# A change to a kernel

A Trainium2 kernel in Tile. Each change is traced through the code before it is run; then its result is given, and at the end why.

## The inputs

From the reference program:

~~~python
D_MODEL = 1024
BATCH = 1
SEQ = 512
DEPTH = 1
PLE_DIM = 256
D_FF = 2816
C_CONV = D_MODEL
CONV_WIDTH = 31
HEAD_DIM = 128
HEADS_PER_GROUP = 4
GROUPS = ((128, 1), (512, 4), (2048, 16))
N_GROUPS = len(GROUPS)
N_HEADS = HEADS_PER_GROUP * N_GROUPS
ATTN_W = N_HEADS * HEAD_DIM
ATTN_OUT_W = HEADS_PER_GROUP * HEAD_DIM
Q_BLOCK = 128
ROPE_THETA = 10000.0
EPS = 1e-6
NEG = -1e30
IN_SPLITS = (2 * C_CONV, ATTN_W, ATTN_W, ATTN_W, 2 * D_MODEL)
IN_W = sum(IN_SPLITS)
kernel_name = "hybrid_gated_conv_dilated_attn_block"
_drawn_inputs = setup_inputs
def setup_inputs(seed: int = 0) -> dict:
    key = jax.random.key(seed)
    ks = iter(jax.random.split(key, 32))
    f32 = jnp.float32
    def w(shape, fan_in, scale=1.0):
        return jax.random.normal(next(ks), shape, f32) * (scale * fan_in ** -0.5)
    def gain(shape):
        return 1.0 + 0.02 * jax.random.normal(next(ks), shape, f32)
    def bias(shape):
        return 0.02 * jax.random.normal(next(ks), shape, f32)
    x = jax.random.normal(next(ks), (BATCH, SEQ, D_MODEL), f32)
    p = jax.random.normal(next(ks), (DEPTH, BATCH, SEQ, PLE_DIM), f32)
    positions = jnp.broadcast_to(jnp.arange(SEQ, dtype=jnp.int32)[None], (BATCH, SEQ))
    L = DEPTH
    return {
        "x": x, "p": p, "positions": positions,
        "g_ffn1": gain((L, D_MODEL)),
        "w_ffn1_gate": w((L, D_MODEL, D_FF), D_MODEL),
        "w_ffn1_up": w((L, D_MODEL, D_FF), D_MODEL),
        "w_ffn1_down": w((L, D_FF, D_MODEL), D_FF),
        "g_mix": gain((L, D_MODEL)),
        "w_in": w((L, D_MODEL, IN_W), D_MODEL),
        "w_dw": w((L, CONV_WIDTH, C_CONV), CONV_WIDTH),
        "b_dw": bias((L, C_CONV)),
        "g_conv_ln": gain((L, C_CONV)),
        "b_conv_ln": bias((L, C_CONV)),
        "w_conv_out": w((L, C_CONV, D_MODEL), C_CONV),
        "w_attn_out": w((L, ATTN_OUT_W, D_MODEL), ATTN_OUT_W),
        "w_mix_out": w((L, D_MODEL, D_MODEL), D_MODEL),
        "g_ffn2": gain((L, D_MODEL)),
        "w_ffn2_gate": w((L, D_MODEL, D_FF), D_MODEL),
        "w_ffn2_up": w((L, D_MODEL, D_FF), D_MODEL),
        "w_ffn2_down": w((L, D_FF, D_MODEL), D_FF),
        "g_ple": gain((L, D_MODEL)),
        "w_ple_gate": w((L, D_MODEL, D_MODEL), D_MODEL),
        "w_ple_proj": w((L, PLE_DIM, D_MODEL), PLE_DIM),
        "g_final": gain((D_MODEL,)),
    }
def setup_inputs(seed=0):
    import zlib
    import numpy as np
    out = dict(_drawn_inputs(seed))
    spreads = {}
    factors = {'g_ffn1': 6.951,
     'g_mix': 7.745,
     'b_dw': 39.76,
     'g_conv_ln': 190.581,
     'b_conv_ln': 184.285,
     'g_ffn2': 29.745,
     'g_ple': 200.0,
     'g_final': 22.633,
     'w_ple_gate': 17.519,
     'p': 3.375,
     'w_ple_proj': 3.372}
    for name, (base, spread) in spreads.items():
        noise = np.random.default_rng([zlib.crc32(name.encode()), seed]).standard_normal(out[name].shape)
        drawn = base * np.exp(spread * noise) if base else spread * noise
        out[name] = __import__('jax').numpy.asarray(drawn.astype(out[name].dtype))
    for name, factor in factors.items():
        out[name] = (out[name] * factor).astype(out[name].dtype)
    return out
~~~

## The kernel

This version passes the check below.

~~~python
import math
from contextlib import ExitStack
import numpy as np
import concourse.bass as bass
import concourse.tile as tile
from concourse import mybir
from concourse._compat import with_exitstack
F32 = mybir.dt.float32
F32R = mybir.dt.float32r
I32 = mybir.dt.int32
AF = mybir.ActivationFunctionType
OP = mybir.AluOpType
AX = mybir.AxisListType
PSUM = bass.MemoryType.PSUM
P = 128
S = 512
D = 1024
DF = 2816
KD = D // P
KF = DF // P
NB = S // P
HD = 128
NSLOT = 4
NG = 3
TAPS = 31
EPS = 1e-6
NEG = -1e30
ISQ = HD ** -0.5
DILATIONS = (1, 4, 16)
V_G1, V_GM, V_G2, V_GP, V_GF, V_BDW, V_GLN, V_BLN = (8 * i for i in range(8))
V_DW = 64
NVEC = 64 + KD * TAPS
C_M0, C_M1, C_M2, C_FREQ = 0, 256, 768, 1280
NCST = 1281
MAGIC = float(0x5F3759DF)
NT = 74
SLAB = 1024
RAW, SPLIT = 3, 3
AHEAD = 2
POOLED = ("win", "v", "ao")
N_GLU, N_QK, N_V, N_GATE = 7, (1, 1, 1, 1, 1, 0), (0, 1, 1, 1), 7
def _pieces():
    rest, out = 2.0 * math.pi, []
    for _ in range(3):
        e = math.floor(math.log2(rest)) - 11
        p = math.floor(rest / 2.0 ** e) * 2.0 ** e
        out.append(p)
        rest -= p
    return out
TWO_PI = _pieces()
ROUND = 12582912.0
def slab_order():
    out = []
    for m in range(KF):
        out += [("g1", m), ("u1", m)]
    out += [("d1", m, j) for m in range(KD) for j in range(3)]
    for c in range(KD):
        out += [("win", 8 + c), ("win", c)]
    for s in range(NSLOT):
        for g in range(NG):
            out += [("win", 16 + 4 * g + s), ("win", 28 + 4 * g + s)]
        out += [("v", s, j) for j in range(4)]
    out += [("win", 48 + m) for m in range(KD)]
    out += [("win", 40 + m) for m in range(KD)]
    out += [("ao", j) for j in range(4)]
    out += [("co", m) for m in range(KD)]
    out += [("mx", m) for m in range(KD)]
    for m in range(KF):
        out += [("g2", m), ("u2", m)]
    out += [("d2", m, j) for m in range(KD) for j in range(3)]
    out += [("pT",), ("pp", 0), ("pp", 1)]
    out += [("pg", m) for m in range(KD)]
    return out
@with_exitstack
def block_kernel(ctx: ExitStack, tc: tile.TileContext, a, out):
    nc = tc.nc
    V, A, PE, G = nc.vector, nc.scalar, nc.tensor, nc.gpsimd
    const = ctx.enter_context(tc.tile_pool(name="const", bufs=1))
    act = ctx.enter_context(tc.tile_pool(name="act", bufs=1))
    wts = ctx.enter_context(tc.tile_pool(name="wts", bufs=1))
    small = ctx.enter_context(tc.tile_pool(name="small", bufs=1))
    psum = ctx.enter_context(tc.tile_pool(name="psum", bufs=1, space=PSUM))
    ctx.enter_context(tc.manual_schedule())
    count = [0]
    def name(n):
        count[0] += 1
        return f"{n}_{count[0]}"
    def T(n, dt=F32, w=S):
        return act.tile([P, w], dt, name=name(n), tag="t", bufs=NT)
    def bank(n="ps"):
        return psum.tile([P, S], F32, name=name(n), tag="ps", bufs=6)
    def tiny(n, w):
        return small.tile([P, w], F32, name=name(n), tag=f"tiny{w}", bufs=10)
    order = slab_order()
    state = {"load": 0, "split": 0, "use": 0}
    raws, halves = {}, {}
    def source(key):
        kind = key[0]
        if kind in ("d1", "d2"):
            lo, hi = ((0, 1024), (1024, 1920), (1920, 2816))[key[2]]
            return a["w_ffn%s_down" % kind[1]][key[1], :, lo:hi]
        if kind == "v":
            return a["w_v"][key[1], key[2]]
        if kind == "pT":
            return a["pT"]
        n = {"g1": "w_ffn1_gate", "u1": "w_ffn1_up", "g2": "w_ffn2_gate", "u2": "w_ffn2_up", "win": "w_in",
             "ao": "w_attn_out", "co": "w_conv_out", "mx": "w_mix_out", "pg": "w_ple_gate", "pp": "w_ple_proj"}[kind]
        return a[n][key[1]]
    def raw_tile():
        return wts.tile([P, SLAB], F32, name=name("wr"), tag="wr", bufs=RAW)
    def split_tiles():
        return (wts.tile([P, SLAB], F32R, name=name("wh"), tag="wh", bufs=SPLIT),
                wts.tile([P, SLAB], F32R, name=name("wl"), tag="wl", bufs=SPLIT))
    def load_one():
        i = state["load"]
        src = source(order[i])
        w = src.shape[-1]
        r = raw_tile()
        nc.sync.dma_start(r[:, :w], src)
        raws[i] = (r, w)
        state["load"] = i + 1
    def split_one():
        i = state["split"]
        r, w = raws.pop(i)
        kind = order[i][0]
        if kind == "pg":
            hs, ls = [], []
            for c in range(2):
                h, l = split(r[:, c * S:(c + 1) * S], "pgw")
                hs.append(h)
                ls.append(l)
            halves[i] = (hs, ls)
        else:
            h, l = split_tiles()
            A.activation(h[:, :w], r[:, :w], AF.Copy)
            if kind in POOLED:
                for c in range(0, w, w // 2):
                    G.tensor_sub(l[:, c:c + w // 2], r[:, c:c + w // 2], h[:, c:c + w // 2].bitcast(F32))
            else:
                V.tensor_sub(l[:, :w], r[:, :w], h[:, :w].bitcast(F32))
            halves[i] = (h, l)
        state["split"] = i + 1
    def slab(key):
        i = state["use"]
        assert order[i] == key, (order[i], key)
        state["use"] = i + 1
        while state["split"] <= min(i + AHEAD, len(order) - 1):
            while state["load"] <= state["split"]:
                load_one()
            split_one()
        while state["load"] < min(state["split"] + RAW, len(order)):
            load_one()
        return halves.pop(i)
    def mm3(ps, wh, wl, xh, xl, start, stop):
        PE.matmul(ps, wh, xh, start=start, stop=False)
        PE.matmul(ps, wh, xl, start=False, stop=False)
        PE.matmul(ps, wl, xh, start=False, stop=stop)
    def unit(ps, key, xs, start=True, stop=True, at=0):
        h, l = slab(key)
        for k, (xh, xl) in enumerate(xs):
            c = slice((at + k) * P, (at + k + 1) * P)
            mm3(ps, h[:, c], l[:, c], xh, xl, start and k == 0, stop and k == len(xs) - 1)
    def split(src, n, scale=None, w=S):
        h, l = T(n + "h", F32R), T(n + "l", F32R)
        hh, ll = h[:, :w], l[:, :w]
        if scale is None:
            A.activation(hh, src, AF.Copy)
            V.tensor_sub(ll, src, hh.bitcast(F32))
        else:
            A.activation(hh, src, AF.Copy, scale=scale)
            V.scalar_tensor_tensor(ll, src, scale, hh.bitcast(F32), op0=OP.mult, op1=OP.subtract)
        return hh, ll
    gains = const.tile([P, V_DW], F32, name="gains")
    taps = const.tile([P, KD * TAPS], F32, name="taps")
    ident = const.tile([P, P], F32, name="ident")
    cst = const.tile([P, NCST], F32, name="cst")
    one = const.tile([P, P], F32, name="one")
    mean = const.tile([P, P], F32, name="mean")
    warm = const.tile([P, 1], F32, name="warm")
    V.memset(one, 1.0)
    V.memset(mean, 1.0 / D)
    A.activation(warm, mean[:, 0:1], AF.Silu)
    def gain(v, c):
        return gains[:, v + c:v + c + 1]
    def begin():
        rs_ = [raw_tile() for _ in range(2)]
        hl = [split_tiles() for _ in range(2)]
        x = [T("x") for _ in range(KD)]
        xs = []
        def piece(i, j):
            c = slice(j * S, (j + 1) * S)
            nc.sync.dma_start(rs_[i][:, c], source(order[i])[:, c])
        def part(i, j):
            c = slice(j * S, (j + 1) * S)
            A.activation(hl[i][0][:, c], rs_[i][:, c], AF.Copy)
            V.tensor_sub(hl[i][1][:, c], rs_[i][:, c], hl[i][0][:, c].bitcast(F32))
        piece(0, 0)
        nc.sync.dma_start(gains, a["vec"][:, :V_DW])
        nc.sync.dma_start(x[0], a["xT"][0])
        piece(1, 0)
        for c in range(1, 4):
            nc.sync.dma_start(x[c], a["xT"][c])
        piece(0, 1)
        piece(1, 1)
        for c in range(4, KD):
            nc.sync.dma_start(x[c], a["xT"][c])
        nc.sync.dma_start(ident, a["eye"])
        state["load"] = state["split"] = 2
        load_one()
        nc.sync.dma_start(cst, a["cst"])
        nc.sync.dma_start(taps, a["vec"][:, V_DW:])
        part(0, 0)
        for c in range(KD):
            xs.append(split(x[c], "xs", gain(V_G1, c)))
            if c == 0:
                part(1, 0)
            if c == 2:
                part(0, 1)
                part(1, 1)
        halves[0], halves[1] = hl
        return x, xs
    class Norm:
        def __init__(self):
            self.acc = self.last = None
        def add(self, t):
            sq = T("sq")[:, :t.shape[-1]]
            A.activation(sq, t, AF.Square)
            self.flush()
            self.last = sq
        def flush(self):
            if self.acc is None:
                self.acc, self.last = self.last, None
            elif self.last is not None:
                V.tensor_add(self.acc, self.acc, self.last)
                self.last = None
        def by_token(self, lo=0, hi=NB, more=()):
            self.flush()
            p = bank("ss")
            n = hi - lo
            for b in range(lo, hi):
                z = p[:, b - lo:b - lo + 1]
                c = slice((b - lo) * P, (b - lo + 1) * P)
                every = [self.acc] + list(more)
                for i, q in enumerate(every):
                    PE.matmul(z, q[:, c], mean[:, 0:1], start=i == 0, stop=i == len(every) - 1)
            m, y, t = (small.tile([P, NB], F32, name=name(q), tag="nt" + q, bufs=2) for q in "myt")
            m, y, t = m[:, :n], y[:, :n], t[:, :n]
            V.tensor_scalar(m, p[:, :n], EPS, None, op0=OP.add)
            V.tensor_scalar(t.bitcast(I32), m.bitcast(I32), 1, None, op0=OP.logical_shift_right)
            V.tensor_scalar(y.bitcast(I32), t.bitcast(I32), -1.0, MAGIC, op0=OP.mult, op1=OP.add)
            for _ in range(3):
                V.tensor_mul(t, m, y)
                V.scalar_tensor_tensor(t, t, -0.5, y, op0=OP.mult, op1=OP.mult)
                V.scalar_tensor_tensor(y, t, 1.5, y, op0=OP.add, op1=OP.mult)
            self.r = y
            return y
        def spread(self):
            d = T("diag")
            for b in range(NB):
                V.tensor_scalar(d[:, b * P:(b + 1) * P], ident, self.r[:, b:b + 1], None, op0=OP.mult)
            p = bank("R")
            PE.matmul(p, one, d, start=True, stop=True)
            return p
        def on_all(self):
            p, R = self.spread(), T("R")
            A.activation(R, p, AF.Copy)
            return R
    def ffn(n, xs, norm, resid, after, first=False):
        R = None
        hid = []
        for m in range(KF):
            pg, pu = bank("pg"), bank("pu")
            tg, tu = T("tg"), T("tu")
            if first and m == 0:
                ga, ua = slab(("g" + n, m)), slab(("u" + n, m))
                for k, (xh, xl) in enumerate(xs):
                    c = slice(k * P, (k + 1) * P)
                    mm3(pg, ga[0][:, c], ga[1][:, c], xh, xl, k == 0, k == KD - 1)
                    mm3(pu, ua[0][:, c], ua[1][:, c], xh, xl, k == 0, k == KD - 1)
                norm.by_token()
                held = pg, pu, tg, tu
                continue
            unit(pg, ("g" + n, m), xs)
            if first and m == 1:
                R = norm.on_all()
                pg_, pu_, tg_, tu_ = held
                held = None
                V.tensor_mul(tg_, pg_, R)
                A.activation(tg_, tg_, AF.Silu)
                V.tensor_mul(tu_, pu_, R)
                V.tensor_mul(tu_, tu_, tg_)
                hid.append(split(tu_, "hid"))
                pg_ = pu_ = tg_ = tu_ = None
            elif m == 0:
                norm.by_token()
            if R is not None:
                V.tensor_mul(tg, pg, R)
                A.activation(tg, tg, AF.Silu)
            unit(pu, ("u" + n, m), xs)
            if R is None:
                R = norm.on_all()
                V.tensor_mul(tg, pg, R)
                A.activation(tg, tg, AF.Silu)
            V.tensor_mul(tu, pu, R)
            V.tensor_mul(tu, tu, tg)
            hid.append(split(tu, "hid"))
        xs.clear()
        for m in range(KD):
            p = bank("pd")
            for j, (k0, k1) in enumerate(((0, 8), (8, 15), (15, 22))):
                unit(p, ("d" + n, m, j), hid[k0:k1], start=j == 0, stop=j == 2)
                background(1)
            V.scalar_tensor_tensor(resid[m], p, 0.5, resid[m], op0=OP.mult, op1=OP.add)
            after(m)
    def into(v, xs, norm, resid):
        def after(m):
            xs.append(split(resid[m], "xs", gain(v, m)))
            norm.add(resid[m])
            if m == KD - 1:
                norm.flush()
        return after
    bg = []
    def background(n):
        for _ in range(min(n, len(bg))):
            bg.pop(0)()
    tabs = {}
    def tables():
        ip = act.tile([P, S], I32, name="ipos", tag="t", bufs=NT)
        nc.sync.dma_start(ip, bass.AP(tensor=a["positions"].tensor, offset=a["positions"].offset, ap=[[0, P], [1, S]]))
        ang, n, nh, nl = T("ang"), T("n"), T("nh", F32R), T("nl")
        sin, cos = T("sin"), T("cos")
        tabs["sin"], tabs["cos"] = sin, cos
        def do(f, *p, **q):
            bg.append(lambda: f(*p, **q))
        def turns():
            do(V.tensor_scalar, n, ang, 1.0 / (2.0 * math.pi), ROUND, op0=OP.mult, op1=OP.add)
            do(V.tensor_scalar, n, n, -ROUND, None, op0=OP.add)
        do(V.tensor_copy, ang, ip)
        do(V.tensor_scalar, ang, ang, cst[:, C_FREQ:C_FREQ + 1], None, op0=OP.mult)
        turns()
        do(V.tensor_copy, nh, n)
        do(V.tensor_sub, nl, n, nh.bitcast(F32))
        for c in TWO_PI:
            do(V.scalar_tensor_tensor, ang, nh.bitcast(F32), -c, ang, op0=OP.mult, op1=OP.add)
            do(V.scalar_tensor_tensor, ang, nl, -c, ang, op0=OP.mult, op1=OP.add)
        turns()
        for c in TWO_PI:
            do(V.scalar_tensor_tensor, ang, n, -c, ang, op0=OP.mult, op1=OP.add)
        do(V.tensor_scalar, ang, ang, 3.1415925, -3.1415925, op0=OP.min, op1=OP.max)
        def end():
            A.activation(sin, ang, AF.Sin)
            V.scalar_tensor_tensor(n, ang, -1.0, ang, op0=OP.mult, op1=OP.max)
            V.tensor_scalar(n, n, -1.0, math.pi / 2, op0=OP.mult, op1=OP.add)
            A.activation(cos, n, AF.Sin)
            V.tensor_scalar(sin[0:64], sin[0:64], -1.0, None, op0=OP.mult)
        bg.append(end)
    x, xs = begin()
    norm = Norm()
    for c in range(KD):
        norm.add(x[c])
    norm.flush()
    h = x
    us, unorm = [], Norm()
    nxt = into(V_GM, us, unorm, h)
    def after1(m):
        nxt(m)
        if m == 0:
            tables()
    ffn("1", xs, norm, h, after1, first=True)
    background(len(bg))
    conv = {}
    summed = []
    def conv_start(cs, glus):
        accs = []
        for c, g in zip(cs, glus):
            acc = psum.tile([P, S], F32, name=name("acc"), tag="cv", bufs=2)
            accs.append(acc)
            w = taps[:, c * TAPS + 30:c * TAPS + 31]
            bg.append(lambda acc=acc, g=g, w=w, c=c: V.tensor_scalar(
                acc, g, w, gain(V_BDW, c), op0=OP.mult, op1=OP.add))
        for s in range(1, TAPS):
            for c, g, acc in zip(cs, glus, accs):
                w = taps[:, c * TAPS + 30 - s:c * TAPS + 31 - s]
                bg.append(lambda acc=acc, g=g, w=w, s=s: V.scalar_tensor_tensor(
                    acc[:, s:], g[:, :S - s], w, acc[:, s:], op0=OP.mult, op1=OP.add))
        def end(c, acc):
            t = T("cv")
            A.activation(t, acc, AF.Copy)
            conv[c] = t
            if not summed:
                summed.append(T("csum"))
                V.tensor_copy(summed[0], acc)
            else:
                V.tensor_add(summed[0], summed[0], acc)
        for c, acc in zip(cs, accs):
            bg.append(lambda c=c, acc=acc: end(c, acc))
    R, glus = None, []
    for c in range(KD):
        p1, p2 = bank("pb"), bank("pa")
        tg, g_ = T("gg"), T("glu")
        unit(p1, ("win", 8 + c), us)
        if R is None:
            rcol = unorm.by_token()
        else:
            V.tensor_mul(tg, p1, R)
            A.activation(tg, tg, AF.Sigmoid)
            background(N_GLU)
        unit(p2, ("win", c), us)
        if R is None:
            R = unorm.on_all()
            V.tensor_mul(tg, p1, R)
            A.activation(tg, tg, AF.Sigmoid)
        V.tensor_mul(g_, p2, R)
        V.tensor_mul(g_, g_, tg)
        if c == 0:
            rc, rs = tabs["cos"], tabs["sin"]
            V.tensor_mul(rc, rc, R)
            V.tensor_mul(rs, rs, R)
        background(N_GLU)
        glus.append(g_)
        if c % 2:
            conv_start((c - 1, c), glus)
            glus = []
    tg = g_ = None
    def rotary(p, n, extra):
        sw, t = T("sw"), T("rot")
        A.activation(sw[0:64], p[64:128], AF.Copy)
        A.activation(sw[64:128], p[0:64], AF.Copy)
        V.tensor_mul(t, p, rc)
        background(1)
        V.tensor_mul(sw, sw, rs)
        background(1)
        V.tensor_add(t, t, sw)
        h, l = T(n + "h", F32R), T(n + "l", F32R)
        A.activation(h, t, AF.Copy)
        background(extra)
        V.tensor_sub(l, t, h.bitcast(F32))
        return h, l
    oT = []
    def width(g, b):
        return P * (min(b + 1, 2) if g == 0 else b + 1)
    def at(g, b):
        return sum(width(x_, b) for x_ in range(g))
    def blocks(g, kb):
        return range(kb, min(kb + 2, NB) if g == 0 else NB)
    parts = [[(1, 0, 0)], [(1, 1, 0), (1, 3, 384)], [(2, 0, 0)], [(2, 1, 0), (2, 3, 384)],
             [(1, 2, 0), (2, 2, 256)], [(0, 0, 0), (0, 1, 256)], [(0, 2, 0), (0, 3, 256)]]
    class Attention:
        def __init__(self, q, k):
            self.q, self.k = q, k
            self.sc, self.mx, self.den, self.pt = {}, {}, {}, {}
        def score(self, b, g):
            if g == 0:
                self.sc[b] = small.tile([P, at(NG, b)], F32, name=name("sc"), tag=f"sc{b}", bufs=1)
                self.mx[b] = tiny("mx", NG)
            w = width(g, b)
            k0 = (b + 1) * P - w
            p = bank("sc")
            mm3(p[:, :w], self.q[g][0][:, b * P:(b + 1) * P], self.q[g][1][:, b * P:(b + 1) * P],
                self.k[g][0][:, k0:k0 + w], self.k[g][1][:, k0:k0 + w], True, True)
            m0 = (C_M1, C_M2)[g - 1] + S - w if g else C_M0 + 2 * P - w
            V.tensor_tensor_reduce(out=self.sc[b][:, at(g, b):at(g, b) + w], in0=p[:, :w], in1=cst[:, m0:m0 + w], op0=OP.add,
                                   op1=OP.max, scale=1.0, scalar=-3.0e38, accum_out=self.mx[b][:, g:g + 1])
        def soft(self, b):
            nm, den, t = tiny("nm", 1), tiny("den", 1), self.sc[b]
            V.tensor_reduce(nm, self.mx.pop(b), AX.X, OP.max, negate=True)
            V.tensor_scalar(nm, nm, ISQ, None, op0=OP.mult)
            A.activation(t, t, AF.Exp, bias=nm, scale=ISQ, accum_out=den)
            self.den[b] = den
        def scale(self, b):
            den = self.den.pop(b)
            V.reciprocal(den, den)
            A.activation(self.sc[b], self.sc[b], AF.Copy, scale=den)
        def turn(self, i):
            p = bank("pt")
            w = 0
            for g, kb, off in parts[i]:
                for b in blocks(g, kb):
                    c = at(g, b) + P * (kb - (max(b - 1, 0) if g == 0 else 0))
                    PE.transpose(p[:, off + (b - kb) * P:off + (b - kb + 1) * P], self.sc[b][:, c:c + P], ident)
                w = off + len(blocks(g, kb)) * P
            self.pt[i] = split(p[:, :w], "pt", w=w)
        def values(self, i):
            if i == 0:
                self.po = bank("po")
            pt = self.pt.pop(i)
            for j, (g, kb, off) in enumerate(parts[i]):
                w = len(blocks(g, kb)) * P
                vh, vl = self.v[kb]
                c = slice(g * HD, (g + 1) * HD)
                ph, pl = (z[:, off:off + w] for z in pt)
                mm3(self.po[:, kb * P:kb * P + w], vh[:, c], vl[:, c], ph, pl, i == 0, i == 6 and j == 1)
            if i == 6:
                oT.append(split(self.po, "oT"))
                self.po = self.v = self.sc = None
        def step(self, n):
            for i in ((), (), (0, 1), (2, 3), (4, 5), (6,))[n]:
                self.values(i)
            for i in ((), (0, 1), (2, 3), (4, 5), (6,), ())[n]:
                self.turn(i)
    SCORES = ((3, 0), (3, 1), (2, 0), (2, 1), (3, 2), (2, 2), (1, 0), (1, 1), (1, 2), (0, 0), (0, 1), (0, 2))
    before = None
    for s in range(NSLOT):
        q, k = [], []
        n = 0
        for g in range(NG):
            for base, dst in ((16, q), (28, k)):
                p = bank("pq")
                unit(p, ("win", base + 4 * g + s), us)
                if before is not None:
                    before.step(n)
                dst.append(rotary(p, "qk", N_QK[n]))
                p = None
                n += 1
        now = Attention(q, k)
        q = k = before = None
        pv = [bank("pv") for _ in range(NB)]
        todo, late = list(SCORES), []
        for j in range(4):
            wh, wl = slab(("v", s, j))
            for b in range(NB):
                for kk in range(2):
                    c = slice(kk * 384, (kk + 1) * 384)
                    xh, xl = (z[:, b * P:(b + 1) * P] for z in us[2 * j + kk])
                    first_, last_ = j == 0 and kk == 0, j == 3 and kk == 1
                    PE.matmul(pv[b][:, :384], xh, wh[:, c], start=first_, stop=False)
                    PE.matmul(pv[b][:, :384], xh, wl[:, c], start=False, stop=False)
                    PE.matmul(pv[b][:, :384], xl, wh[:, c], start=False, stop=last_)
                if 3 <= NB * j + b < 15:
                    qb, g = todo.pop(0)
                    now.score(qb, g)
                    if late:
                        now.scale(late.pop(0))
                    if g == 2:
                        now.soft(qb)
                        late.append(qb)
                background(N_V[j])
        wh = wl = None
        now.q = now.k = None
        now.scale(late.pop())
        now.v = [split(pv[b][:, :384], "v", rcol[:, b:b + 1], w=384) for b in range(NB)]
        pv = None
        before, now = now, None
    sg, cv = {}, []
    ln = Norm()
    lead = {}
    def center(cs):
        for c in cs:
            V.tensor_sub(conv[c], conv[c], lead["mean"])
            ln.add(conv[c])
    def normal(cs):
        for c in cs:
            V.tensor_mul(conv[c], conv[c], lead["R"])
    def swish(cs):
        for c in cs:
            A.activation(conv[c], conv[c], AF.Silu, bias=gain(V_BLN, c), scale=gain(V_GLN, c))
            cv.append(split(conv.pop(c), "cv"))
    def average():
        lead["mean"] = p = bank("pm")
        PE.matmul(p, mean, summed[0], start=True, stop=True)
    def root():
        lead.pop("mean")
        ln.by_token()
    def spread():
        lead["R"] = ln.spread()
    def both(f, p, g, q):
        return lambda: (f(p), g(q))
    lns = [lambda: None, average, lambda: center((0, 1, 2, 3)), lambda: center((4, 5, 6, 7)), lambda: ln.flush(), root,
           spread, lambda: normal((0, 1, 2)), both(normal, (3, 4, 5), swish, (0, 1, 2)),
           both(normal, (6, 7), swish, (3, 4, 5)), lambda: (lead.clear(), swish((6, 7)))]
    def side(n):
        if not bg:
            if lns:
                lns.pop(0)()
        else:
            background(n)
    n = 0
    for base in (48, 40):
        for m in range(KD):
            p = bank("pg")
            unit(p, ("win", base + m), us)
            t = T("sg")
            V.tensor_mul(t, p, R)
            A.activation(t, t, AF.Sigmoid)
            sg[base, m] = t
            if n < 6:
                before.step(n)
            n += 1
            side(N_GATE)
    before = None
    us.clear()
    background(len(bg))
    for j in range(4):
        wh, wl = slab(("ao", j))
        for i in range(2):
            m = 2 * j + i
            p = bank("pb")
            for kk in range(4):
                c = slice((4 * i + kk) * P, (4 * i + kk + 1) * P)
                mm3(p, wh[:, c], wl[:, c], oT[kk][0], oT[kk][1], kk == 0, kk == 3)
            V.tensor_mul(sg[48, m], sg[48, m], p)
        side(0)
    oT.clear()
    while lns:
        side(0)
    mg = []
    for m in range(KD):
        p = bank("py")
        unit(p, ("co", m), cv)
        t = sg.pop((40, m))
        V.tensor_mul(t, t, p)
        V.tensor_add(t, t, sg.pop((48, m)))
        mg.append(split(t, "mg"))
    cv.clear()
    xs, norm = [], Norm()
    nxt2 = into(V_G2, xs, norm, h)
    for m in range(KD):
        p = bank("px")
        unit(p, ("mx", m), mg)
        V.tensor_add(h[m], h[m], p)
        nxt2(m)
    mg.clear()
    gs, gnorm = [], Norm()
    ffn("2", xs, norm, h, into(V_GP, gs, gnorm, h))
    pTh, pTl = slab(("pT",))
    pp = []
    for j in range(2):
        wh, wl = slab(("pp", j))
        for i in range(4):
            p = bank("pp")
            for kk in range(2):
                c = slice((2 * i + kk) * P, (2 * i + kk + 1) * P)
                z = slice(kk * S, (kk + 1) * S)
                mm3(p, wh[:, c], wl[:, c], pTh[:, z], pTl[:, z], kk == 0, kk == 1)
            t = T("pp")
            A.activation(t, p, AF.Copy)
            pp.append(t)
        if j == 0:
            gnorm.by_token()
    Rg = gnorm.on_all()
    pTh = pTl = wh = wl = None
    H = S // 2
    kept = []
    fin = []
    def turn_out(half, m):
        for b in range(2):
            if m % 4 == 0:
                fin[half][b].append(bank("py"))
            PE.transpose(fin[half][b][m // 4][:, (m % 4) * P:(m % 4 + 1) * P], hg[half][m][:, b * P:(b + 1) * P], ident)
    def put_out(half, r):
        for b in range(2):
            for c in range(2):
                y = T("y")
                if c:
                    A.activation(y, fin[half][b][c], AF.Copy, scale=r[:, b:b + 1])
                else:
                    V.tensor_scalar(y, fin[half][b][c], r[:, b:b + 1], None, op0=OP.mult)
                t0 = (2 * half + b) * P
                nc.sync.dma_start(out[t0:t0 + P, c * S:(c + 1) * S], y)
    hg = [[], []]
    fnorm = [Norm(), Norm()]
    steps = {}
    def gate(half, m, p):
        t = T("gt")[:, :H]
        V.tensor_mul(t, p[:, :H], Rg[:, half * H:(half + 1) * H])
        A.activation(t, t, AF.Sigmoid)
        steps[half, m] = t
    def add_on(half, m):
        z = slice(half * H, (half + 1) * H)
        t, u = steps.pop((half, m)), T("hg")[:, :H]
        V.tensor_mul(t, t, pp[m][:, z])
        V.tensor_add(t, t, h[m][:, z])
        A.activation(u, t, AF.Copy, scale=gain(V_GF, m))
        hg[half].append(u)
        if m < KD - 2:
            fnorm[half].add(t)
        else:
            q = T("sq")[:, :H]
            V.tensor_mul(q, t, t)
            rest[half].append(q)
    rest = [[], []]
    last = None
    for half in range(2):
        z = slice(half * H, (half + 1) * H)
        fin.append([[], []])
        for m in range(KD):
            if half == 0:
                kept.append(slab(("pg", m)))
            wh, wl = kept[m]
            p = bank("pg")
            for k, (xh, xl) in enumerate(gs):
                c = slice((k % 4) * P, (k % 4 + 1) * P)
                mm3(p[:, :H], wh[k // 4][:, c], wl[k // 4][:, c], xh[:, z], xl[:, z], k == 0, k == KD - 1)
            gate(half, m, p)
            if last is not None:
                add_on(*last)
            last = half, m
            if half and m == 1:
                fnorm[0].flush()
            if half and m == 2:
                r = fnorm[0].by_token(0, 2, rest[0])
            if half and m in (3, 4):
                for c in range(4 * (m - 3), 4 * (m - 2)):
                    turn_out(0, c)
            if half and m == 5:
                put_out(0, r)
            if half and m == KD - 1:
                for c in range(KD - 2):
                    turn_out(1, c)
    turn_out(1, KD - 2)
    add_on(*last)
    r = fnorm[1].by_token(2, 4, rest[1])
    turn_out(1, KD - 1)
    put_out(1, r)
def _masks():
    i = np.arange(P)[:, None]
    prev = i + P - np.arange(2 * P)[None]
    m0 = (prev >= 0) & (prev <= P)
    ms = [m0]
    for dil in DILATIONS[1:]:
        same = (i - np.arange(P)[None]) % dil == 0
        ms.append(np.concatenate([same, same, same, same & (i >= np.arange(P)[None])], axis=1))
    return np.where(np.concatenate(ms, axis=1), np.float32(0), np.float32(NEG)).astype(np.float32)
def _constants():
    freq = np.float32(10000.0) ** (-np.arange(0, HD, 2, dtype=np.float32) / np.float32(HD))
    return np.concatenate([_masks(), np.tile(freq, 2)[:, None].astype(np.float32)], axis=1)
def _cols(w):
    k, m = w.shape
    return np.ascontiguousarray(w.reshape(k // P, P, m // P, P).transpose(2, 1, 0, 3).reshape(m // P, P, k))
def _layout(i):
    g = {n: np.asarray(v) for n, v in i.items()}
    f = {}
    f["xT"] = np.ascontiguousarray(g["x"][0].T).reshape(KD, P, S)
    f["pT"] = np.ascontiguousarray(g["p"][0, 0].T.reshape(2, P, S).transpose(1, 0, 2)).reshape(P, 2 * S)
    f["positions"] = np.ascontiguousarray(g["positions"])
    for n in ("w_ffn1_gate", "w_ffn1_up", "w_ffn1_down", "w_ffn2_gate", "w_ffn2_up", "w_ffn2_down", "w_conv_out",
              "w_mix_out", "w_ple_gate"):
        f[n] = _cols(g[n][0])
    w = g["w_in"][0]
    f["w_in"] = _cols(np.concatenate([w[:, :5120], w[:, 6656:]], axis=1))
    v = w[:, 5120:6656].reshape(4, 2, P, NG, NSLOT, HD)
    f["w_v"] = np.ascontiguousarray(v.transpose(4, 0, 2, 1, 3, 5).reshape(NSLOT, 4, P, 768))
    f["w_attn_out"] = np.ascontiguousarray(
        _cols(g["w_attn_out"][0]).reshape(4, 2, P, 512).transpose(0, 2, 1, 3).reshape(4, P, 1024))
    f["w_ple_proj"] = np.ascontiguousarray(
        _cols(g["w_ple_proj"][0]).reshape(2, 4, P, 256).transpose(0, 2, 1, 3).reshape(2, P, 1024))
    vs = [g["g_ffn1"][0], g["g_mix"][0], g["g_ffn2"][0], g["g_ple"][0], g["g_final"], g["b_dw"][0], g["g_conv_ln"][0],
          g["b_conv_ln"][0]]
    vs = [z.reshape(KD, P).T for z in vs]
    f["vec"] = np.ascontiguousarray(
        np.concatenate(vs + [g["w_dw"][0].reshape(TAPS, KD, P).transpose(2, 1, 0).reshape(P, KD * TAPS)], axis=1))
    f["cst"] = _constants()
    f["eye"] = np.eye(P, dtype=np.float32)
    return f
def kernel(**inputs):
    import concourse.bacc as _bacc
    from concourse.bass_utils import run_bass_kernel_spmd as _run
    nc = _bacc.Bacc("TRN2", target_bir_lowering=False, num_devices=1)
    arrays = {f"in_{n}": v for n, v in _layout(inputs).items()}
    aps = {n[3:]: nc.dram_tensor(n, v.shape, mybir.dt.from_np(v.dtype), kind="ExternalInput").ap()
           for n, v in arrays.items()}
    y = nc.dram_tensor("out_y", (S, D), F32, kind="ExternalOutput").ap()
    with tile.TileContext(nc) as tc:
        block_kernel(tc, aps, y)
    r = _run(nc, [arrays], core_ids=[0])
    return np.asarray(r.results[0]["out_y"]).reshape(1, S, D)
~~~

## The check

Each version is built for the chip and then run in the instruction-level simulator with its race detector on. The run must end, and the outputs must be finite and agree with the reference within bounds. A version can fail by a data race, a semaphore race, a deadlock, NaN or inf, wrong values, a read of memory that it has not written, or a refusal by the build. The simulator fills memory that was never written with NaN and refuses most reads of bytes that still belong to an earlier tile. Tile gives a tile its slot at its first write; tiles of one tag take their slots in the order in which the code first writes them, while other ready work may be reordered; a deadlock over slots is found when the kernel is built. The race detector takes semaphore waits and drains, with what follows from them, as order. Queue order serves between TensorE's matmuls and transposes, except in the row-tile case below; on another engine it does not order a compute instruction's write after an earlier compute instruction's read, whatever the distance. It also counts as data races, when nothing orders them, two engines on one PSUM bank and 32-partition quadrant, reads included; two matmuls from different row tiles of one tiling mode into one bank and quadrant; and two Pool instructions in which different Q7 cores both read or both write the same 16 partitions, the cores being counted from each operand's start partition. A wait on an engine's compute instruction covers its earlier compute instructions. Most reads of SBUF or PSUM bytes last written under another tensor's name are refused, padding included.

## Change 1, to the kernel above

~~~diff
--- before.py
+++ after.py
@@ -33,12 +33,16 @@
 C_M0, C_M1, C_M2, C_FREQ = 0, 256, 768, 1280
 NCST = 1281
 MAGIC = float(0x5F3759DF)
-NT = 74
+NT = 66
 SLAB = 1024
-RAW, SPLIT = 3, 3
+RAW = 3
+SPLIT = 3
 AHEAD = 2
 POOLED = ("win", "v", "ao")
-N_GLU, N_QK, N_V, N_GATE = 7, (1, 1, 1, 1, 1, 0), (0, 1, 1, 1), 7
+N_GLU = (0, 0, 7, 7, 7, 7, 7, 7, 7, 7, 7, 7, 7, 7, 7, 7)
+N_QK = (1, 1, 1, 1, 1, 0)
+N_V = (0, 1, 1, 1)
+N_GATE = 7
 def _pieces():
     rest, out = 2.0 * math.pi, []
     for _ in range(3):
@@ -404,7 +408,7 @@
         else:
             V.tensor_mul(tg, p1, R)
             A.activation(tg, tg, AF.Sigmoid)
-            background(N_GLU)
+            background(N_GLU[2 * c])
         unit(p2, ("win", c), us)
         if R is None:
             R = unorm.on_all()
@@ -416,7 +420,7 @@
             rc, rs = tabs["cos"], tabs["sin"]
             V.tensor_mul(rc, rc, R)
             V.tensor_mul(rs, rs, R)
-        background(N_GLU)
+        background(N_GLU[2 * c + 1])
         glus.append(g_)
         if c % 2:
             conv_start((c - 1, c), glus)
~~~

### Trace

1. The diff, in order.
- `NT = 74` becomes 66. `T()` and `ipos` take it as `bufs=NT` for tag "t" in pool `act`, tiles of 128 x 2048 bytes, so eight slots fewer (16 KiB per partition).
- `RAW, SPLIT = 3, 3` becomes two lines with the same values, so tags "wr", "wh" and "wl" keep 3 slots.
- `N_GLU` becomes a 16-entry tuple; `N_QK`, `N_V` and `N_GATE` keep their values.
- `background(N_GLU)` becomes `background(N_GLU[2 * c])` and `background(N_GLU[2 * c + 1])`.

2. `N_GLU` indices. c runs 0..7, so 2c+1 reaches 15 and the tuple has 16 entries. Entries 0 and 1 are 0, the rest 7. At c=0, `bg` is empty: `background(len(bg))` ran just before the loop and the first `conv_start` comes at the end of c=1. The two zeros therefore change nothing. For c>=1 the numbers are as before. No other use of `N_GLU` is printed. The emitted work is identical there.

3. What is left is the slot count. Every `T` tile is tag "t": `x` (8, kept as `resid`), each `split` (2 tiles per call), `sq`, `tg`, `tu`, `R`, the tables, and so on. Does 66 hold the live set in every phase? A tile frees once its last accessor has run.

4. FFN 1, gate/up loop. Fixed: x 8, xs 16, R 1 = 25. Finished `hid` pairs add 2 per m. At m=0..1 this is small. At m=10 it is 25+20 = 45, plus tg and tu = 47. At m=20 it is 25+40 = 65; `tg` makes 66, and `V.tensor_mul(tu, pu, R)` asks for a 67th. `tg` cannot be released, since `V.tensor_mul(tu, tu, tg)` reads it after.

5. Is m=20 already a cycle? The xs tiles are last read by the matmuls of m=21, slabs 42 and 43. Slab 41 (`u20`) splits up to 43 (`i + AHEAD`), and this is emitted before the `tu` multiply. The split of 43 needs the "wh"/"wl" slots of slab 40, which TensorE frees. PSUM needs pu20, pg21 and pu21, three of 6 banks. So TensorE can finish m=21 while VectorE stands at `tu`, provided the builder lets the other engine's ready work go on. That releases 16 xs tiles. On that reading the step closes by this rescue, with no slack at all.

6. Down loop of FFN 1. All 22 pairs of `hid` stay live: each m reads all of `hid[0:22]`, so none is released before m=7. Base: hid 44 + resid 8 = 52. `after(m)` adds an xs pair by `split(resid[m], ...)`, kept in `us` for the mixer. `norm.add` holds `acc` and `last`, two tiles from m=1 on, and a third briefly while the new `sq` is written.

7. The tables add more. `tables()` runs in `after1(0)`, and `background(1)` after each unit then pops three operations per m from m=1. Numbered: 1 copy `ang`, 2 frequency, 3-4 `turns` (n), 5 `nh`, 6 `nl`, 7-12 the pieces with nh and nl, 13-14 turns, 15-17 pieces, 18 clamp, 19 `end` (sin, cos). Thus m=1 does 1-3, m=2 does 4-6, m=3 does 7-9, m=4 does 10-12, m=5 does 13-15, m=6 does 16-18, and m=7 starts with 19. `ip` is free after 1, nh and nl after 12, ang and n only after 19.

8. Counts by hand.
- Before after(3): 52 + 6 xs + acc, last 2 + ang, n, nh, nl 4 = 64. The xs pair gives 66. The `sq` write wants a 67th. `self.flush()` emits `V.tensor_add(self.acc, self.acc, self.last)`, which does not read the new `sq` and can run on VectorE; it frees `last`. Total 66 again.
- m=4: operations 10-12 free nh and nl, 64. after(4): pair, 66. `sq` gets the slot of `last` as above, 66: 52 + 10 + 2 + 2.
- m=5: operations 13-15 write no new tile and release none. after(5): `A.activation(hh, src, AF.Copy, scale=scale)` writes `xsh`, which asks for slot 67.

9. Who could release one at that point?
- `last`: its reader is the flush inside `norm.add(resid[5])`, behind the `xsl` subtraction on VectorE, which reads the unwritten `xsh`.
- `acc`: read at the mixer's `by_token`.
- `ang`, `n`: released by operation 19 at m=7, behind the same VectorE instruction.
- the xs pairs and resid: read by later phases.
- `hid`: first released by unit `("d1", 7, 0)`.

10. Can TensorE run ahead to m=7 as it did in step 5? At `("d1", 5, 2)` the splits have reached `("d1", 6, 1)`. The split of `("d1", 6, 2)` is an `A.activation` plus `V.tensor_sub` emitted at slab `("d1", 6, 0)`, after after(5). ScalarE stands at `xsh`, ahead of that activation in its order. TensorE can do 6,0 and 6,1 and then waits for weights. The unit for m=7 is out of reach. The cycle is: `xsh` of m=5 needs a slot; a slot needs `d1,7,0`; that needs split weights behind `xsh` on ScalarE.

11. Could a freer scheduler move the weight splits ahead? The kernel enters `tc.manual_schedule()`, whose name points to the written order on each engine; its text is not printed. A scheduler reordering ScalarE and VectorE at will could reach m=7, but that is the only escape. With 74 slots the same place needs 68 for the pair and 69 with `sq`; m=6 reaches 71, and m=7 with sin and cos about 75 before counting hid releases, which TensorE's m=7 units supply. This agrees with the passing version being near its limit.

12. Remaining places. FFN 2 repeats 44+8 plus pairs without the tables: after(5) gives 52+12+2 = 66 and after(6) asks for more, so it would also be short. SBUF space only shrinks. No new operand or engine pairing appears.

13. Weighing. The tuple edits are neutral. The slot cut meets a demand of 67 tiles at m=5 of FFN 1's down loop with no release reachable in code order, and this does not depend on timing. The forecast is a deadlock over tag "t" slots, found at build. The residual doubt is how freely ready work may be reordered.

Verdict before the run: it deadlocks (chance of passing: 8 in 100).

### Result

The version deadlocked.

~~~text
DeadlockException: Deadlock detected!
Tile wr_400_2378 (needed by I-2379, InstDMACopy from kernel.py::123) is waiting for a slot of tag 'wr' of pool 'wts' (bufs=3); all of that tag's slots are held by wr_387_2282, wr_390_2313, wr_393_2341.
Tile xsh_394_2366 (needed by I-2368, InstActivation from kernel.py::174) is waiting for a slot of tag 't' of pool 'act' (bufs=66); all of that tag's slots are held by ang_326_1888, hidh_107_566, hidh_119_638, hidh_131_710, hidh_143_782, hidh_155_854, hidh_167_926, hidh_179_998, hidh_191_1070, hidh_203_1142, hidh_215_1214, hidh_227_1286, hidh_239_1358, hidh_251_1430, hidh_263_1502, hidh_275_1574, hidh_287_1646, hidh_299_1718, hidh_311_1790, hidh_66_312, hidh_71_350, hidh_83_422, hidh_95_494, hidl_108_567, hidl_120_639, hidl_132_711, hidl_144_783, hidl_156_855, hidl_168_927, hidl_180_999, hidl_1 [cut]
If the tiles on a line above must be live at the same time, raise bufs= for their tag or give some of them another tag.
  line 767, in kernel: with tile.TileContext(nc) as tc:
~~~

## Why change 1 failed

Another version passed the same check. Against the failing version:

~~~diff
--- before.py
+++ after.py
@@ -33,13 +33,13 @@
 C_M0, C_M1, C_M2, C_FREQ = 0, 256, 768, 1280
 NCST = 1281
 MAGIC = float(0x5F3759DF)
-NT = 66
+NT = 74
 SLAB = 1024
 RAW = 3
 SPLIT = 3
 AHEAD = 2
 POOLED = ("win", "v", "ao")
-N_GLU = (0, 0, 7, 7, 7, 7, 7, 7, 7, 7, 7, 7, 7, 7, 7, 7)
+N_GLU = (0, 0) + (6,) * 14
 N_QK = (1, 1, 1, 1, 1, 0)
 N_V = (0, 1, 1, 1)
 N_GATE = 7
~~~

`NT = 66` causes it. In FFN 1's down loop every tag "t" `hid` half stays live until `("d1", 7, 0)`: 44 tiles, plus 8 `x`. When `after(5)` starts, five xs pairs (10), `acc` and `last` (2), and `ang` and `n` (2, until `end`) are also live: 52 + 10 + 2 + 2 = 66. The next write, `A.activation(hh, src, AF.Copy, scale=scale)`, needs slot 67.

Counting `name()` calls from `ang_326`, with 13 names per m, gives `xsh_394` at m=5, so the message names this write. It lists `ang_326` and `hid` halves as holders; the rest is cut.

None is released. `end` comes at m=7. The first `hid` tiles fall free at `("d1", 7, 0)`. The split of `("d1", 6, 2)` follows `xsh_394` in ScalarE's order, so TensorE stops after 6,1. By the same count `wr_387` holds 6,2, and `wr_390` and `wr_393` hold 7,0 and 7,1. `wr_400` is 7,2, waiting as a result.

`NT = 74` cures it: counted before any `hid` release, the peak there is 73, at m=7. The edit of `N_GLU` acts only after this loop and has no part. The rule, slots taken at first write, comes from the check's text.

On a chip. The build stops while the instructions are being ordered, so no program exists and nothing reaches a chip.

The trace in hindsight. Steps 8 to 10 decided it: 66 live tiles, `xsh` of m=5, and TensorE stopping after 6,1. The message and the name count confirm all three, and the rescue in step 5 held.

Step 11, "about 75 before counting hid releases", is false. `ang` and `n` are freed before that pair, so it is 70 + 2 + 1 = 73. Its doubt about a freer scheduler, on unprinted text, is settled: no split was moved ahead.

Step 12, "so it would also be short", is false by the code (not run). At `after(6)` the split of `("d2", 7, 0)` already stands ahead, emitted at slab `("d2", 6, 1)`, so TensorE can free 16 `hid` tiles.

To carry over. When a shared tag's `bufs` is cut, count the live tiles at each first write, then check whether the instruction that frees one can run without anything queued behind the blocked write, weight splits included.
